# A change to a kernel

A Trainium2 kernel in Tile. Each change is traced through the code before it is run; then its result is given, and at the end why.

## The inputs

From the reference program:

~~~python
D_MODEL = 1024
BATCH = 1
SEQ = 512
DEPTH = 2
GROUP_WIDTH = D_MODEL // 4
MIX_WIDTH = 4 * GROUP_WIDTH
FOX_HEADS = 4
FOX_HEAD_DIM = GROUP_WIDTH // FOX_HEADS
Q_BLOCK = 128
GLA_HEADS = 4
GLA_DV = GROUP_WIDTH // GLA_HEADS
GLA_DK = GLA_DV // 2
GLA_GATE_RANK = 16
GLA_GATE_TAU = 16.0
GLA_CHUNK = 64
MLA_HEADS = 4
MLA_NOPE_DIM = 64
MLA_ROPE_DIM = 32
MLA_V_DIM = GROUP_WIDTH // MLA_HEADS
MLA_Q_LORA = 256
MLA_KV_LORA = 128
ROPE_THETA = 10000.0
SSM_D_INNER = GROUP_WIDTH
SSM_HEAD_DIM = 64
SSM_HEADS = SSM_D_INNER // SSM_HEAD_DIM
SSM_GROUPS = 2
SSM_STATE = 128
SSM_CONV = 4
SSM_CHUNK = 128
SSM_CONV_DIM = SSM_D_INNER + 2 * SSM_GROUPS * SSM_STATE
FFN_HIDDEN = -(-8 * D_MODEL // (3 * 256)) * 256
EPS = 1e-6
IN_COLS = sum(IN_SPLITS)
kernel_name = "hybrid_fox_gla_mla_ssd_block"
~~~

The reference program's inputs, by name, type and shape:

~~~text
x: float32 [1, 512, 1024]
positions: int32 [1, 512]
norm1: float32 [2, 1024]
w_in: float32 [2, 1024, 3000]
fox_f_bias: float32 [2, 4]
gla_gate_w2: float32 [2, 16, 128]
gla_gate_b: float32 [2, 128]
gla_out_norm: float32 [2, 64]
mla_q_norm: float32 [2, 256]
mla_w_uq: float32 [2, 256, 384]
mla_kv_norm: float32 [2, 128]
mla_w_ukv: float32 [2, 128, 512]
ssm_conv_w: float32 [2, 4, 768]
ssm_conv_b: float32 [2, 768]
ssm_dt_bias: float32 [2, 4]
ssm_A_log: float32 [2, 4]
ssm_D: float32 [2, 4]
ssm_norm: float32 [2, 256]
w_out: float32 [2, 1024, 1024]
norm2: float32 [2, 1024]
w_gate: float32 [2, 1024, 2816]
w_up: float32 [2, 1024, 2816]
w_down: float32 [2, 2816, 1024]
final_norm: float32 [1024]
~~~

## The kernel

This version passes the check below. Parts that the changes do not touch are left out, as marked.

~~~python
import numpy as np
import concourse.bass as bass
import concourse.tile as tile
from concourse import mybir
AF = mybir.ActivationFunctionType
ALU = mybir.AluOpType
F32 = mybir.dt.float32
F32R = mybir.dt.float32r
I32 = mybir.dt.int32
PSUM = bass.MemoryType.PSUM
P = 128
T = 512
NB = T // P
D = 1024
KC = D // P
HID = 2816
HC = HID // P
EPS = 1e-6
FQ, FK, FV, FF = 0, 256, 512, 768
GQ, GK, GV, GR, GG = 772, 900, 1028, 1284, 1540
MCQ, MCKV, MKR = 1556, 1812, 1940
SZ, SXBC, SDT = 1972, 2228, 2996
NEG = -1.0e30
TAU = 16.0
AHEAD = 2
RAWS, PARTS = 2, 3
LOOKAHEAD = 2
RATE_F, RATE_M, RATE_S, RATE_G = 2, 2, 1, 2
WARM = 11
ROPE_AT = 3
SECOND_HALF = 4
PAD = 72
FIRST = """N0 A0 P00 N1 A1 P10 P01 P11 N2 P02 P12 B0 N3 P03 P13 B1 N4 P04 P14 N5 P05 P15 N6 P06 P16 N7 P07 P17 W2 Q0 Q1 Q2 Q3
Q4 Q5 Q6 Q7"""
ORDERED = {mybir.EngineType.PE, mybir.EngineType.DVE, mybir.EngineType.Activation}
FRONT_COLS = (GR, GR + 128, SZ, SZ + 128) + tuple(SXBC + 128 * j for j in range(6))
RINGS = dict(a=8, b=8, c=8, l=8, rg=2, m=2, gv=2, fv=2, as_=4, at=4, g=6, f=6)
ACT_SET = "natural_log_exp_and_others"
HID_PARTS = ((0, 8), (8, 15), (15, 22))
def _rope_inv():
    return np.float32(10000.0) ** (-(np.arange(16, dtype=np.float32) / np.float32(16.0)))
def _unit(w):
    k = w.shape[0] // P
    return w.reshape(k, P, -1).transpose(1, 0, 2).reshape(P, -1)
def _weights(I, depth=2):
    units, shapes = [], []
    def add(*ws):
        u = np.concatenate([_unit(w) for w in ws], 1)
        shapes.append((u.shape[1] // ws[0].shape[1], ws[0].shape[1]))
        units.append(np.pad(u, ((0, 0), (0, 1024 - u.shape[1]))))
    for l in range(depth):
# ... lines 52 to 55 left out
        small = np.zeros((D, P), np.float32)
        for dst, src, n in ((0, FF, 4), (4, SDT, 4), (32, GG, 16), (64, MKR, 32), (96, MKR + 16, 16), (112, MKR, 16)):
            small[:, dst:dst + n] = win[:, src:src + n]
        add(small)
        for c0 in FRONT_COLS[2:] + (FK, FQ):
# ... lines 61 to 81 left out
def _columns(I):
    rows = [np.asarray(I[n]).reshape(-1, P) for n in ("norm1", "norm2", "ssm_conv_w", "ssm_conv_b", "gla_gate_b",
                                                     "mla_q_norm", "mla_kv_norm", "ssm_norm", "final_norm")]
    rows.append(np.tile(I["gla_out_norm"], (1, 2)))
    bc = np.stack([I[n] for n in ("fox_f_bias", "ssm_dt_bias", "ssm_A_log", "ssm_D")], 1).reshape(1, 32)
    d = np.repeat(np.asarray(I["ssm_D"]).reshape(4, 2), 64, 1).T
    c = np.arange(P) % 32
    rope = np.stack([_rope_inv()[c % 16], np.where(c < 16, -1.0, 1.0)], 1)
    return np.ascontiguousarray(np.concatenate([np.concatenate(rows).T, np.tile(bc, (P, 1)), d, rope], 1), np.float32)
def _pieces():
    full = 6.283185307179586476925286766559
    rest, out = full, []
    for bits in (8, 8, 8, 24):
        m, e = np.frexp(rest)
        q = np.floor(m * 2.0 ** bits) / 2.0 ** bits * 2.0 ** e
        out.append(float(np.float32(q)))
        rest = rest - out[-1]
    return out
def trunk(tc, I, out, shapes, depth=2):
    nc = tc.nc
    PE, V, S, G = nc.tensor, nc.vector, nc.scalar, nc.gpsimd
    def blk(i, n=P):
        return slice(i * n, (i + 1) * n)
    from contextlib import ExitStack
    with ExitStack() as es:
        pool = lambda name, bufs=1, **k: es.enter_context(tc.tile_pool(name=name, bufs=bufs, **k))
        cp = pool("const")
        xp = pool("resid")
        ap = pool("act", bufs=8)
        wp = pool("weights", bufs=3)
        sp = pool("small", bufs=1)
        mp = pool("mix", bufs=1)
        sp.tile([P, PAD], F32, tag="pad", name="pad")
# ... lines 115 to 117 left out
        def ps_proj(name):
            return pj.tile([P, T], F32, tag="pj", name=name)
        def ps_mix(name):
            return pm.tile([P, T], F32, tag="pm", name=name)
        def ps_acc(name):
            return pa.tile([P, T], F32, tag="pa", name=name)
        def tmp(tag, name, cols=T, dt=F32, parts=P):
            return mp.tile([parts, cols], dt, tag=tag, bufs=RINGS[tag], name=name)
        xT = [xp.tile([P, T], F32, name=f"xT{k}") for k in range(KC)]
        def load_x(k):
            nc.sync.dma_start(xT[k], I["x"][k])
        pcv = cp.tile([P, 176], F32, name="pcv")
        nc.scalar.dma_start(pcv[:, :152], I["columns"])
        col = lambda i: pcv[:, i:i + 1]
        bc = pcv[:, 114:146].rearrange("p (l c) -> p l c", l=2)
        dcol = pcv[:, 146:150].rearrange("p (l c) -> p l c", l=2)
        rc = pcv[:, 150:152]
        ones = cp.tile([P, P], F32, name="ones")
        V.memset(ones, 1.0)
        onec = ones[:, 0:1]
        ident = cp.tile([P, P], F32, name="ident")
        G.affine_select(ident, ones, pattern=[[-1, P]], compare_op=ALU.is_equal, fill=0.0, base=0,
                        channel_multiplier=1)
        pps = ps_mix("pps")
        for _ in range(WARM):
            PE.matmul(pps[:, P:2 * P], lhsT=ones, rhs=ones, start=True, stop=True)
        S.preload_act_table_set(ACT_SET)
        tri = cp.tile([P, P], F32, name="tri")
        G.affine_select(tri, ones, pattern=[[1, P]], compare_op=ALU.is_ge, fill=0.0, base=0,
                        channel_multiplier=-1)
        zeros = tmp("f", "zeros", P)
        V.memset(zeros, 0.0)
        maskT = cp.tile([P, P], F32, name="maskT")
        G.affine_select(maskT, zeros, pattern=[[1, P]], compare_op=ALU.is_ge, fill=NEG, base=0,
                        channel_multiplier=-1)
        maskA = cp.tile([P, T], F32, name="maskA")
        V.memset(maskA, 0.0)
        G.affine_select(maskA[:, 384:512], zeros, pattern=[[-1, P]], compare_op=ALU.is_ge, fill=-NEG, base=0,
                        channel_multiplier=1)
        ones_h = cp.tile([P, P], F32, name="ones_h")
        V.memset(ones_h, 0.0)
        V.memset(ones_h[0:64, 0:64], 1.0)
        V.memset(ones_h[64:128, 64:128], 1.0)
        gmask = cp.tile([P, 64], I32, name="gmask")
        sel = cp.tile([72, 4, P], F32R, name="sel")
        def selectors():
            for half in range(2):
                V.tensor_copy(gmask[blk(half, 64)], tri[blk(half, 64), blk(half, 64)])
            for h in range(4):
                V.tensor_tensor(sel[:, h, :], ident[0:72, 4 + h:5 + h].broadcast_to((72, P)),
                                ident[0:72, 68 + h:69 + h].broadcast_to((72, P)), op=ALU.add)
        gsgn = cp.tile([P, 8], F32, name="gsgn")
        gbias = cp.tile([P, 2, 8], F32, name="gbias")
        gfac = cp.tile([P, 2, 8], F32, name="gfac")
        def gate_constants():
            V.memset(gsgn[:, 0:4], -1.0)
            V.memset(gsgn[:, 4:8], 1.0)
            V.tensor_tensor(gbias, bc[:, :, 0:8], gsgn.unsqueeze(1).broadcast_to((P, 2, 8)), op=ALU.mult)
            V.memset(gfac, -1.0)
            S.activation(gfac[:, :, 4:8], bc[:, :, 8:12], AF.Exp)
            V.tensor_scalar(gfac[:, :, 4:8], gfac[:, :, 4:8], -1.0, None, op0=ALU.mult)
        cs = cp.tile([P, T], F32, name="cs")
        def rope_angles():
            ang, kk, ab = tmp("g", "ang"), tmp("g", "kk"), tmp("g", "ab")
            posi = tmp("g", "posi", T, I32)
            nc.scalar.dma_start(posi, I["positions"].broadcast_to((P, T)))
            V.tensor_copy(ang, posi)
            V.tensor_scalar(ang, ang, rc[:, 0:1], None, op0=ALU.mult)
# ... lines 186 to 192 left out
            V.tensor_scalar(ab, ab, -1.0, float(np.pi / 2), op0=ALU.mult, op1=ALU.add)
            V.memset(cs[0:64], 1.0)
            return ang, ab
        def rope_tables(ang, ab):
            S.activation(cs[64:96], ab[64:96], AF.Sin)
            last = S.activation(cs[96:128], ang[96:128], AF.Sin)
            V.tensor_scalar(cs[96:128], cs[96:128], rc[96:128, 1:2], None, op0=ALU.mult)
            return last
        class Weights:
            def __init__(self):
                self.loaded, self.ready, self.n = [], [], 0
            def load(self, parts=1):
                i, (nk, ncol) = self.n, shapes[self.n]
                self.n += 1
                raw = wp.tile([P, 1024], F32, tag="wr", bufs=RAWS, name=f"wr{i}")
                self.loaded.append((raw, i, nk, ncol))
                for c in (blk(j, nk * ncol // parts) for j in range(parts)):
                    nc.sync.dma_start(raw[:, c], I["weights"][i][:, c])
                    yield
            def split(self, pieces=1):
                if not self.loaded:
                    list(self.load())
                raw, i, nk, ncol = self.loaded.pop(0)
                n = nk * ncol
                h, lo = (wp.tile([P, 1024], F32R, tag=f"w{c}", bufs=PARTS, name=f"w{c}{i}") for c in "hl")
                for c in (blk(j, n // pieces) for j in range(pieces)):
                    S.copy(h[:, c], raw[:, c])
                    V.tensor_tensor(lo[:, c], raw[:, c], h.bitcast(F32)[:, c], op=ALU.subtract)
                    yield h, lo
                self.ready.append(tuple(t[:, :n].rearrange("p (k c) -> p k c", k=nk) for t in (h, lo)))
            def prefetch(self, n):
                while (self.n < len(shapes) or self.loaded) and len(self.ready) < n:
                    for _ in self.split():
                        pass
            def get(self):
                self.prefetch(AHEAD + 1)
                return self.ready.pop(0)
        W = Weights()
        def prod(ps, w, act, c0=0, ks=None, t=slice(0, T), nk=None):
            wh, wl = w
            n = len(act) if ks is None else nk or KC
            for k in range(n) if ks is None else ks:
                ah, al = (a[:, t] for a in act[k])
                PE.matmul(ps, lhsT=wh[:, k, c0:c0 + P], rhs=ah, start=k == 0, stop=False)
                PE.matmul(ps, lhsT=wl[:, k, c0:c0 + P], rhs=ah, start=False, stop=False)
                last = PE.matmul(ps, lhsT=wh[:, k, c0:c0 + P], rhs=al, start=False, stop=k == n - 1)
            return last
        def prod_tok(ps, parts, b):
            n = len(parts)
            for k, ((ah, al), wh, wl) in enumerate(parts):
                PE.matmul(ps, lhsT=ah[:, blk(b)], rhs=wh, start=k == 0, stop=False)
                PE.matmul(ps, lhsT=ah[:, blk(b)], rhs=wl, start=False, stop=False)
                PE.matmul(ps, lhsT=al[:, blk(b)], rhs=wh, start=False, stop=k == n - 1)
        def rsqrt(ps, n, tag, name, r=None):
            v, t = tmp(tag, f"{name}v"), tmp(tag, f"{name}t")
            r = tmp(tag, f"{name}r") if r is None else r
            V.tensor_scalar(v, ps, 1.0 / n, EPS, op0=ALU.mult, op1=ALU.add)
            S.activation(t, v, AF.Ln)
            S.activation(r, t, AF.Exp, scale=-0.5)
            S.activation(t, r, AF.Square)
            V.scalar_tensor_tensor(v, t, -0.5, v, op0=ALU.mult, op1=ALU.mult)
            V.scalar_tensor_tensor(r, v, 1.5, r, op0=ALU.add, op1=ALU.mult)
            return r
        def rsqrt_col(src, name, n=NB):
            v, t = (sp.tile([P, n], F32, tag=f"rc{i}", name=f"{name}{i}") for i in "vt")
            r = sp.tile([P, n], F32, tag="rcr", bufs=2, name=f"{name}c")
            V.tensor_scalar(v, src, 1.0 / D, EPS, op0=ALU.mult, op1=ALU.add)
            S.activation(t, v, AF.Ln)
            S.activation(r, t, AF.Exp, scale=-0.5)
            V.tensor_tensor(t, r, r, op=ALU.mult)
            V.scalar_tensor_tensor(v, t, -0.5, v, op0=ALU.mult, op1=ALU.mult)
            V.scalar_tensor_tensor(r, v, 1.5, r, op0=ALU.add, op1=ALU.mult)
            return r
        class Norm:
            def __init__(self, g0, name):
                self.g0, self.name, self.act, self.acc = g0, name, [], None
            def chunk(self, k, src=None):
                name, g = self.name, col(self.g0 + k)
                src = xT[k] if src is None else src
                ah = ap.tile([P, T], F32R, tag="ah", name=f"{name}h{k}")
                al = ap.tile([P, T], F32R, tag="al", name=f"{name}l{k}")
                high = S.activation(ah, src, AF.Copy, scale=g)
                low = V.scalar_tensor_tensor(al, src, g, ah.bitcast(F32), op0=ALU.mult, op1=ALU.subtract)
                self.act.append((ah, al))
                self.last = high, low
            def square(self, k, adds=None):
                if k == 0:
                    self.acc = tmp("g", f"{self.name}acc")
                    S.activation(self.acc, xT[k], AF.Square)
                else:
                    sq = tmp("f", f"{self.name}q{k}")
                    square = S.activation(sq, xT[k], AF.Square)
                    (adds or (V if k == KC - 1 else G)).tensor_tensor(self.acc, self.acc, sq, op=ALU.add)
                    return square
            def columns(self):
                self.ps = ps_mix(f"{self.name}ms")
                for b in range(NB):
                    PE.matmul(self.ps[:, b:b + 1], lhsT=self.acc[:, blk(b)], rhs=onec, start=True, stop=True)
                self.col = rsqrt_col(self.ps[:, 0:4], self.name)
            def spread(self):
                dg = tmp("f", f"{self.name}dg")
                V.tensor_tensor(dg.rearrange("p (b t) -> p b t", b=NB), ident.unsqueeze(1).broadcast_to((P, NB, P)),
                                self.col.unsqueeze(2).broadcast_to((P, NB, P)), op=ALU.mult)
                ps = ps_mix(f"{self.name}sp")
                PE.matmul(ps, lhsT=ones, rhs=dg, start=True, stop=True)
                r = sp.tile([P, T], F32, tag="rn", name=f"{self.name}r")
                S.copy(r, ps)
                return r
            def first_two(self, pa_, pb_, split=KC - 1, with_col=True):
                wa, wb = W.get(), W.get()
                for ks in (range(split), range(split, KC)):
                    for ps, w in ((pa_, wa), (pb_, wb)):
                        last = prod(ps, w, self.act, ks=ks)
                if self.acc is None:
                    high, low = self.last
                    with tc.issue_after(high.ins), tc.issue_after(low.ins):
                        for k in range(KC):
                            self.square(k, V)
                with tc.issue_after(last.ins):
                    if with_col:
                        self.columns()
                        return self.spread()
                    ps = ps_mix(f"{self.name}ms")
                    PE.matmul(ps, lhsT=ones, rhs=self.acc, start=True, stop=True)
                    return rsqrt(ps, D, "f", self.name, sp.tile([P, T], F32, tag="rn", name=f"{self.name}r"))
        def mix_tile(name):
            return tmp("m", f"{name}mix")
        def mix_operand(src, name):
            h = ap.tile([P, T], F32R, tag="ah", name=f"{name}mh")
            lo = ap.tile([P, T], F32R, tag="al", name=f"{name}ml")
            S.copy(h, src)
            V.tensor_tensor(lo, src, h.bitcast(F32), op=ALU.subtract)
            return h, lo
        def joint_gates(l, sm, res):
            ps = ps_mix(f"jg{l}")
            for b in range(NB):
                PE.transpose(ps[:, 8 * b:8 * b + 8], sm[0:8, blk(b)], ident[0:8, 0:8])
            j = lambda nm: sp.tile([P, 4, 8], F32, tag=f"j{nm}", name=f"j{nm}{l}")
            f2 = lambda t: t.rearrange("p b c -> p (b c)")
            bcast = lambda t: t.unsqueeze(1).broadcast_to((P, 4, 8))
            y, e, s, s2, p, spl, a, csum, tot = (j(n) for n in ("y", "e", "s", "q", "p", "sp", "a", "cs", "tot"))
            V.tensor_tensor(y, ps[:, 0:32].rearrange("p (b c) -> p b c", b=4), bcast(gsgn), op=ALU.mult)
            V.tensor_tensor(y, y, bcast(gbias[:, l, :]), op=ALU.add)
            V.scalar_tensor_tensor(e, y, -1.0, y, op0=ALU.mult, op1=ALU.max)
            S.activation(e, e, AF.Exp, scale=-1.0)
            V.tensor_scalar(s, e, 2.0, None, op0=ALU.add)
            V.reciprocal(s, s)
            V.tensor_tensor(s, e, s, op=ALU.mult)
            V.tensor_tensor(s2, s, s, op=ALU.mult)
            V.tensor_scalar(p, s2, 2.0 / 17, None, op0=ALU.mult)
            for k in range(7, 0, -1):
                V.scalar_tensor_tensor(p, p, 2.0 / (2 * k + 1), s2, op0=ALU.add, op1=ALU.mult)
            V.scalar_tensor_tensor(p, p, 2.0, s, op0=ALU.add, op1=ALU.mult)
            V.scalar_tensor_tensor(spl, y, 0.0, p, op0=ALU.max, op1=ALU.add)
            V.tensor_tensor(a, spl, bcast(gfac[:, l, :]), op=ALU.mult)
            yield
            pc_ = ps_mix(f"jc{l}")
            PE.matmul(pc_[:, 0:32], lhsT=tri, rhs=f2(a), start=True, stop=True)
            PE.matmul(pc_[:, 32:64], lhsT=ones, rhs=f2(a), start=True, stop=True)
            V.tensor_copy(f2(csum), pc_[:, 0:32])
            V.tensor_copy(f2(tot), pc_[:, 32:64])
            pre = sp.tile([P, 3, 4], F32, tag="jpre", name=f"jpre{l}")
            V.tensor_copy(pre[:, 0, :], tot[:, 0, 0:4])
            for b in (1, 2):
                V.tensor_tensor(pre[:, b, :], pre[:, b - 1, :], tot[:, b, 0:4], op=ALU.add)
            V.tensor_tensor(csum[:, 1:4, 0:4], csum[:, 1:4, 0:4], pre, op=ALU.add)
            yield
            pr = ps_mix(f"jr{l}")
            for b in range(NB):
                PE.transpose(pr[0:8, blk(b)], csum[:, b, :], ident)
            rows = sm[0:8]
            S.copy(rows, pr[0:8, :])
            rr = sp.tile([72, T], F32R, tag="jrr", name=f"jrr{l}")
            G.memset(rr.bitcast(F32), 0.0)
            V.tensor_copy(rr[0:8], rows)
            V.tensor_tensor(rr[64:72], rows, rr.bitcast(F32)[0:8], op=ALU.subtract)
            ncs = sp.tile([P, 4, 4], F32, tag="jn", name=f"jn{l}")
            V.tensor_scalar(ncs, csum[:, :, 4:8], -1.0, None, op0=ALU.mult)
            dec = sp.tile([P, 4, 4], F32, tag="jd", name=f"jd{l}")
            V.tensor_tensor(dec, ncs, tot[:, :, 4:8], op=ALU.add)
            res.update(rr=rr, spl=spl, ncs=ncs, dec=dec, tot=tot)
        def ssm(l, fr, g_, res):
            rr, spl, ncs, dec, tot = (g_[n] for n in ("rr", "spl", "ncs", "dec", "tot"))
            z, xs, Bm, Cm = fr[0:2], fr[2:4], fr[4:6], fr[6:8]
            S.activation(dec, dec, AF.Exp)
            V.tensor_tensor(dec, dec, spl[:, :, 4:8], op=ALU.mult)
            etot = sp.tile([P, 4, 4], F32, tag="jet", name=f"jet{l}")
            S.activation(etot, tot[:, :, 4:8], AF.Exp)
            lt = lambda nm: tmp("l", f"{nm}{l}")
            xdt, xdc, bt, st = ([lt(f"{nm}{i}") for i in range(2)] for nm in ("xdt", "xdc", "bt", "st"))
            for b0 in (0, 2):
                ps = ps_mix(f"xt{l}_{b0}")
                for b in (b0, b0 + 1):
                    for c in range(2):
                        PE.transpose(ps[:, blk(2 * (b - b0) + c)], xs[c][:, blk(b)], ident)
                v4 = lambda t: t.rearrange("p (b h d) -> p b h d", b=2, h=4)
                bc4 = lambda t: t.unsqueeze(3).broadcast_to((P, 2, 4, 64))
# ... lines 390 to 392 left out
            for g in range(2):
                ps = ps_mix(f"bt{l}_{g}")
                for b in range(3):
                    PE.transpose(ps[:, blk(b)], Bm[g][:, blk(b)], ident)
                S.copy(bt[g][:, 0:384], ps[:, 0:384])
            yield
            sv = [st[0][:, 0:256], st[0][:, 256:512], st[1][:, 0:256]]
            for b in range(3):
                ps = ps_mix(f"st{l}_{b}")
                for g in range(2):
                    PE.matmul(ps[:, blk(g)], lhsT=bt[g][:, blk(b)], rhs=xdc[b // 2][:, blk(2 * (b % 2) + g)], start=True,
                              stop=True)
                if b == 0:
                    V.tensor_copy(sv[0], ps[:, 0:256])
                else:
                    for h in range(4):
                        V.scalar_tensor_tensor(sv[b][:, blk(h, 64)], sv[b - 1][:, blk(h, 64)], etot[:, b, h:h + 1],
                                               ps[:, blk(h, 64)], op0=ALU.mult, op1=ALU.add)
            yield
            for g in range(2):
                sc = ps_mix(f"sc{l}_{g}")
                for b in range(NB):
                    PE.matmul(sc[:, blk(b)], lhsT=Bm[g][:, blk(b)], rhs=Cm[g][:, blk(b)], start=True, stop=True)
                y = ps_acc(f"y{l}_{g}")
                scs = tmp("g", f"scs{l}_{g}")
                S.copy(scs, sc)
                ws, ces = [], []
                for hh in range(2):
                    h = 2 * g + hh
                    pb = ps_mix(f"pb{l}_{h}")
                    PE.matmul(pb, lhsT=sel[:, h, :], rhs=rr, start=True, stop=True)
                    ce = tmp("g", f"ce{l}_{h}", 384)
                    S.activation(ce, pb[:, P:T], AF.Exp)
# ... lines 426 to 428 left out
                    V.tensor_tensor(w, pb.rearrange("p (b l) -> p b l", b=4),
                                    maskT.unsqueeze(1).broadcast_to((P, 4, P)), op=ALU.add)
                    for b in range(NB):
                        S.activation(w[:, b, :], w[:, b, :], AF.Exp, bias=ncs[:, b, h:h + 1])
                    V.tensor_tensor(wf, wf, scs, op=ALU.mult)
                    ws.append(w)
                    ces.append(ce)
                    yield
                for b in range(NB):
                    for hh in range(2):
                        PE.matmul(y[blk(hh, 64), blk(b)], lhsT=xdt[b // 2][:, blk(4 * (b % 2) + 2 * g + hh, 64)],
                                  rhs=ws[hh][:, b, :], start=True, stop=not b)
                    for hh in range(2):
                        if b:
                            PE.matmul(y[blk(hh, 64), blk(b)], lhsT=sv[b - 1][:, blk(2 * g + hh, 64)],
                                      rhs=ces[hh][:, blk(b - 1)], start=False, stop=True)
                t = mix_tile(f"ssm{l}_{g}")
                V.scalar_tensor_tensor(t, xs[g], dcol[:, l, g:g + 1], y, op0=ALU.mult, op1=ALU.add)
                G.tensor_tensor(t, t, z[g], op=ALU.mult)
                q = tmp("g", f"sq{l}_{g}")
                S.activation(q, t, AF.Square)
                yield
                pn = ps_mix(f"sn{l}_{g}")
                PE.matmul(pn, lhsT=ones, rhs=q, start=True, stop=True)
                rn = rsqrt(pn, P, "g", f"sn{l}_{g}")
                V.scalar_tensor_tensor(t, t, col(100 + 2 * l + g), rn, op0=ALU.mult, op1=ALU.mult)
                res.append(t)
        def gla_gate(l, sm, res):
            w2 = sp.tile([48, P], F32, tag="w2", name=f"w2{l}")
            nc.gpsimd.dma_start(w2[32:48], I["gla_gate_w2"][l])
            pg = ps_mix(f"gg{l}")
            PE.matmul(pg, lhsT=w2[32:48], rhs=sm[32:48, :], start=True, stop=True)
            b2 = col(92 + l)
            mn, e = tmp("g", f"gmn{l}"), tmp("g", f"ge{l}")
            V.tensor_scalar(mn, pg, b2, 0.0, op0=ALU.add, op1=ALU.min)
            S.activation(e, pg, AF.Abs, bias=b2)
            S.activation(e, e, AF.Exp, scale=-1.0)
            S.activation(e, e, AF.Ln, bias=onec)
            G.tensor_tensor(mn, mn, e, op=ALU.subtract)
            yield
            restart = tmp("g", f"gre{l}")
            G.memset(restart, 1.0)
            G.memset(restart.rearrange("p (c t) -> p c t", c=8)[:, :, 0:1], 0.0)
            Gc = tmp("c", f"gG{l}")
            V.tensor_tensor_scan(Gc, restart, mn, 0.0, op0=ALU.mult, op1=ALU.add)
            res.append(Gc)
        def gla(l, q, k, v, rg, Gc, res):
# ... lines 476 to 478 left out
            dl, ek = tmp("g", f"gdl{l}"), tmp("g", f"gek{l}")
            V.tensor_tensor(c8(dl), G8, G8[:, :, 63:64].broadcast_to((P, 8, 64)), op=ALU.subtract)
            S.activation(ek, dl, AF.Exp, scale=-1.0 / TAU)
            G.tensor_tensor(ek, ek, k, op=ALU.mult)
            eq = tmp("c", f"gq{l}")
            S.activation(eq, Gc, AF.Exp, scale=1.0 / TAU)
            eg = sp.tile([P, 8], F32, tag="geg", name=f"geg{l}")
            V.tensor_copy(eg.unsqueeze(2), c8(eq)[:, :, 63:64])
            G.tensor_tensor(eq, eq, q, op=ALU.mult)
            yield
            pk = ps_mix(f"gk{l}")
            for b in range(NB):
                PE.transpose(pk[:, blk(b)], ek[:, blk(b)], ident)
            kt = tmp("at", f"gkt{l}")
            S.copy(kt, pk)
            d, e32 = tmp("g", f"gd{l}"), tmp("g", f"ge32{l}")
            V.tensor_tensor(c8(d), G8, G8[:, :, 31:32].broadcast_to((P, 8, 64)), op=ALU.subtract)
            S.activation(c8(e32)[:, :, 0:32], c8(d)[:, :, 0:32], AF.Exp, scale=-1.0 / TAU)
            S.activation(c8(e32)[:, :, 32:64], c8(d)[:, :, 32:64], AF.Exp, scale=1.0 / TAU)
            d2, eqd, ekd = tmp("g", f"gd2{l}"), tmp("g", f"geqd{l}"), tmp("g", f"gekd{l}")
            V.tensor_tensor(c16(d2), G16, G16[:, :, 15:16].broadcast_to((P, 16, 32)), op=ALU.subtract)
            S.activation(eqd, d2, AF.Exp, scale=1.0 / TAU)
            S.activation(ekd, d2, AF.Exp, scale=-1.0 / TAU)
            yield
            def roles(h):
                qs, ks = (tmp("a", f"{nm}{l}_{h}", parts=96) for nm in ("gqs", "gks"))
                a = 32 * h
                first = lambda t, a: c8(t[a:a + 32])[:, :, 0:32]
                second = lambda t, a: c8(t[a:a + 32])[:, :, 32:64]
                for t, src, ed, half in ((qs, q, eqd, second), (ks, k, ekd, first)):
                    G.memset(t, 0.0)
                    V.tensor_tensor(half(t, 0), half(src, a), half(e32, a), op=ALU.mult)
                    V.tensor_tensor(first(t, 32), first(src, a), first(ed, a), op=ALU.mult)
                    V.tensor_tensor(second(t, 64), second(src, a), second(ed, a), op=ALU.mult)
                return qs, ks
            st = [None]
            for c in range(7):
                hp = 64 * (c % 2)
                ps = ps_mix(f"gs{l}_{c}")
                for h in range(4):
                    PE.matmul(ps[blk(h, 32), 0:64], lhsT=kt[hp:hp + 64, 128 * (c // 2) + 32 * h:128 * (c // 2) + 32 * h + 32],
                              rhs=v[c // 4][hp:hp + 64, blk(4 * (c // 2 % 2) + h, 64)], start=True, stop=True)
                s = mp.tile([P, 64], F32, tag=f"gst{c}", name=f"gst{l}_{c}")
                if c:
                    V.scalar_tensor_tensor(s, st[-1], eg[:, c:c + 1], ps[:, 0:64], op0=ALU.mult, op1=ALU.add)
                else:
                    V.tensor_copy(s, ps[:, 0:64])
                st.append(s)
                if c % 2:
                    yield
            for pr in range(2):
                o = ps_acc(f"go{l}_{pr}")
                ats = []
                for hh in range(2):
                    h = 2 * pr + hh
                    qs, ks = roles(h)
                    pt = ps_mix(f"ga{l}_{h}")
                    for c in range(8):
                        hp = 64 * (c % 2)
                        PE.matmul(pt[hp:hp + 64, blk(c // 2, 64)], lhsT=ks[:, blk(c, 64)], rhs=qs[:, blk(c, 64)],
                                  start=True, stop=True)
                    at = tmp("at", f"gat{l}_{h}")
                    G.memset(at, 0.0)
                    at = at.rearrange("p (b i) -> p b i", b=4)
                    for hf in range(2):
                        sl = blk(hf, 64)
                        V.copy_predicated(at[sl, :, sl], gmask[sl].unsqueeze(1).broadcast_to((64, 4, 64)),
                                          pt[sl, 0:256].rearrange("p (c i) -> p c i", c=4))
                    ats.append(at)
                    yield
                for b in range(NB):
                    for hh in range(2):
                        PE.matmul(o[blk(hh, 64), blk(b)], lhsT=v[b // 2][:, blk(4 * (b % 2) + 2 * pr + hh, 64)],
                                  rhs=ats[hh][:, b, :], start=b == 0, stop=False, skip_group_check=True)
                for c in range(1, 8):
                    for hh in range(2):
                        h = 2 * pr + hh
                        PE.matmul(o[blk(hh, 64), blk(c, 64)], lhsT=st[c][blk(h, 32), :],
                                  rhs=eq[blk(h, 32), blk(c, 64)], start=False, stop=True, skip_group_check=True)
                sq = tmp("c", f"gsq{l}_{pr}")
                S.activation(sq, o, AF.Square)
                yield
                pn = ps_mix(f"gn{l}_{pr}")
                PE.matmul(pn, lhsT=ones_h, rhs=sq, start=True, stop=True)
                rn = rsqrt(pn, 64, "c", f"gn{l}_{pr}")
                V.scalar_tensor_tensor(sq, o, col(112 + l), rn, op0=ALU.mult, op1=ALU.mult)
                G.tensor_tensor(rg[pr], sq, rg[pr], op=ALU.mult)
                res.append(rg[pr])
        def attention(l, nm, terms, v, res):
            def front(h, qb):
                n, u = (qb + 1) * P, f"{nm}{l}_{h}_{qb}"
                ps = ps_mix(f"s{u}")
                for i, (q, k, d) in enumerate(terms[h]):
                    PE.matmul(ps[:, :n], lhsT=q[:d, blk(qb)], rhs=k[:d, :n], start=i == 0, stop=i == len(terms[h]) - 1)
                s = tmp("as_", f"as{u}")
                mx = sp.tile([P, 2], F32, tag="amx", bufs=6, name=f"mx{u}")
# ... lines 575 to 580 left out
            def turn(p, qb, ss):
                ts = []
                for k0 in range(0, qb + 1, 2):
                    kbs = range(k0, min(k0 + 2, qb + 1))
                    u, n = f"{nm}{l}_{p}_{qb}_{k0}", 2 * P * len(kbs)
                    pt = ps_mix(f"pt{u}")
                    for kb in kbs:
                        for hh in range(2):
                            PE.transpose(pt[:, blk(2 * (kb - k0) + hh)], ss[hh][:, blk(kb)], ident)
                    t = tmp("at", f"at{u}")
                    S.copy(t[:, :n], pt[:, :n])
                    ts.append(t)
                return ts
            def values(p, qb, ts, o):
                for kb in range(qb + 1):
                    for hh in range(2):
                        PE.matmul(o[blk(hh, 64), blk(qb)], lhsT=v[kb // 2][:, blk(4 * (kb % 2) + 2 * p + hh, 64)],
                                  rhs=ts[kb // 2][:, blk(2 * (kb % 2) + hh)], start=kb == 0, stop=kb == qb)
            blocks = [(p, qb) for p in range(2) for qb in range(NB)]
            o, held, turned = None, [], []
            for j in range(len(blocks) + 2):
                if j < len(blocks):
                    while len(terms) <= 2 * blocks[j][0] + 1:
                        yield
                if j >= 2:
                    p, qb = blocks[j - 2]
                    if qb == 0:
                        o = ps_acc(f"{nm}o{l}_{p}")
                    values(p, qb, turned.pop(0), o)
                    if qb == NB - 1:
                        res.append(mix_operand(o, f"{nm}{l}_{p}"))
                if j < len(blocks):
                    p, qb = blocks[j]
                    held.append([front(2 * p, qb)])
                    yield
                    held[-1].append(front(2 * p + 1, qb))
                if 0 < j <= len(blocks):
                    turned.append(turn(*blocks[j - 1], held.pop(0)))
                yield
        def latents(l, nm, chunks, g0, res):
            sqs = []
            for i, c in enumerate(chunks):
                sq = tmp("f", f"msq{nm}{l}_{i}")
                S.activation(sq, c, AF.Square)
                sqs.append(sq)
            if len(sqs) == 2:
                G.tensor_tensor(sqs[0], sqs[0], sqs[1], op=ALU.add)
            yield
            ps = ps_mix(f"mn{nm}{l}")
            PE.matmul(ps, lhsT=ones, rhs=sqs[0], start=True, stop=True)
            rn = rsqrt(ps, P * len(chunks), "f", f"mr{nm}{l}")
            yield
            for i, c in enumerate(chunks):
                V.scalar_tensor_tensor(c, c, col(g0 + i), rn, op0=ALU.mult, op1=ALU.mult)
                h = tmp("l", f"m{nm}h{l}_{i}", dt=F32R)
                lo = tmp("l", f"m{nm}l{l}_{i}", dt=F32R)
                S.copy(h, c)
                V.tensor_tensor(lo, c, h.bitcast(F32), op=ALU.subtract)
                res.append((h, lo))
        def last_part(us):
            acc, xg, banks, end = tmp("g", "nfacc"), [], {}, {}
            def feature(m, ps, t):
                V.tensor_tensor(xT[m][:, t], xT[m][:, t], ps[:, t], op=ALU.add)
                V.tensor_scalar(xg[m][:, t], xT[m][:, t], col(104 + m), None, op0=ALU.mult)
                sq = tmp("f", f"nfq{m}_{t.start}") if m else acc
                S.activation(sq[:, t], xT[m][:, t], AF.Square)
                if m == KC - 1:
                    end[t.start] = sq
                elif m:
                    (G if m < KC - 2 else V).tensor_tensor(acc[:, t], acc[:, t], sq[:, t], op=ALU.add)
            def turn(b, m, bank=None):
                if (b, m // 4) not in banks:
                    banks[b, m // 4] = bank(f"fo{b}_{m // 4}")
                PE.transpose(banks[b, m // 4][:, blk(m % 4)], xg[m][:, blk(b)], ident)
            pair = []
            for m in range(KC):
                xg.append(ap.tile([P, T], F32, tag="ah", name=f"xg{m}"))
# ... lines 658 to 663 left out
                for b in range(2):
                    turn(b, m, ps_acc if m >= 4 else ps_mix)
            def part(i, half, ks):
                m, ps, w = pair[i]
                t = blk(half, 256)
                last = prod(ps[:, t], w, us, ks=ks, t=t, nk=len(us))
                if ks[-1] == len(us) - 1:
                    feature(m, ps, t)
                return last
            def finish(half):
                bs = range(2 * half, 2 * half + 2)
                for m in range(4, KC) if half else (6, 7):
                    for b in bs:
                        turn(b, m, ps_acc)
                ps = ps_mix(f"fms{half}")
                for b in bs:
                    for sq in (acc, end[256 * half]):
                        PE.matmul(ps[:, b % 2:b % 2 + 1], lhsT=sq[:, blk(b)], rhs=onec, start=sq is acc,
                                  stop=sq is not acc)
                rc = rsqrt_col(ps[:, 0:2], f"nf{half}", 2)
                for h in range(2):
# ... lines 685 to 705 left out
            def __init__(self):
                self.act = []
            def start(self, gen, rate=1):
                self.act.append((gen, rate))
            def step(self):
                for item in list(self.act):
                    for _ in range(item[1]):
                        if next(item[0], self) is self:
                            self.act.remove(item)
                            break
            def drain(self, *gens):
                while any(g in [a[0] for a in self.act] for g in gens):
                    self.step()
        R = Runner()
# ... lines 720 to 729 left out
        def first(op):
            k = int(op[-1])
            if op[0] == "N":
                norm.chunk(k)
            elif op[0] == "A":
                halves.append(W.split(2))
                w2.append([t.rearrange("p (k c) -> p k c", k=KC) for t in next(halves[k])])
            elif op[0] == "B":
                list(halves[k])
                W.ready.pop()
            elif op[0] == "W":
                list(W.split())
            elif op[0] == "P":
                j = int(op[1])
                prod(ps2[j], w2[j], norm.act, ks=[k])
            elif op[0] == "Q":
                squares = norm.square(k, V)
                return squares
# ... lines 748 to 754 left out
        for l in range(depth):
# ... lines 756 to 762 left out
            sm = sp.tile([P, T], F32, tag="sm", name=f"sm{l}")
# ... lines 764 to 797 left out
            def behind(gen):
                for i in range(99):
                    with tc.issue_after(silu.ins):
                        if next(gen, gen) is gen:
                            return
                    yield
# ... lines 804 to 806 left out
            def plain(tag, name, scale=1.0):
                ps = ps_proj(f"{name}{l}")
                prod(ps, W.get(), act)
                t = tmp(tag, f"{name}t{l}")
                V.scalar_tensor_tensor(t, ps, scale, r, op0=ALU.mult, op1=ALU.mult)
                R.step()
                return t
            def tokens(tag):
                v = [tmp(tag, f"{tag}{l}_{i}") for i in range(2)]
                ws = [W.get(), W.get()]
                parts = [(act[k], ws[k // 4][0][:, k % 4, :], ws[k // 4][1][:, k % 4, :]) for k in range(KC)]
                for b in range(NB):
                    ps = ps_proj(f"{tag}p{l}_{b}")[:, 0:256]
                    prod_tok(ps, parts, b)
                    S.activation(v[b // 2][:, blk(b % 2, 256)], ps, AF.Copy, scale=rcol[:, b:b + 1])
                    if b % 2:
                        R.step()
                return v
# ... lines 825 to 963 left out
_INS = ["x", "positions", "norm1", "w_in", "fox_f_bias", "gla_gate_w2", "gla_gate_b", "gla_out_norm",
        "mla_q_norm", "mla_w_uq", "mla_kv_norm", "mla_w_ukv", "ssm_conv_w", "ssm_conv_b", "ssm_dt_bias",
        "ssm_A_log", "ssm_D", "ssm_norm", "w_out", "norm2", "w_gate", "w_up", "w_down", "final_norm"]
def kernel(**inputs):
# ... lines 968 to 974 left out
    arrays, I = {}, {}
    for n, a in laid.items():
        arrays[f"in_{n}_dram"] = a = np.ascontiguousarray(a)
        I[n] = nc.dram_tensor(f"in_{n}_dram", a.shape, mybir.dt.from_np(a.dtype), kind="ExternalInput").ap()
    out = nc.dram_tensor("out_0_dram", (1, T, D), F32, kind="ExternalOutput").ap()
# ... lines 980 to 984 left out
~~~

## The check

Each version is built for the chip and then run in the instruction-level simulator with its race detector on. The run must end, and the outputs must be finite and agree with the reference within bounds. A version can fail by a data race, a semaphore race, a deadlock, NaN or inf, wrong values, a read of memory that it has not written, or a refusal by the build. The simulator fills memory that was never written with NaN and refuses most reads of bytes that still belong to an earlier tile. Tile gives a tile its slot at its first write; tiles of one tag take their slots in the order in which the code first writes them, while other ready work may be reordered; a deadlock over slots is found when the kernel is built. The race detector takes semaphore waits and drains, with what follows from them, as order. Queue order serves between TensorE's matmuls and transposes, except in the row-tile case below; on another engine it does not order a compute instruction's write after an earlier compute instruction's read, whatever the distance. It also counts as data races, when nothing orders them, two engines on one PSUM bank and 32-partition quadrant, reads included; two matmuls from different row tiles of one tiling mode into one bank and quadrant; and two Pool instructions in which different Q7 cores both read or both write the same 16 partitions, the cores being counted from each operand's start partition. A wait on an engine's compute instruction covers its earlier compute instructions. Most reads of SBUF or PSUM bytes last written under another tensor's name are refused, padding included.

## Change 1, to the kernel above

~~~diff
--- before.py
+++ after.py
@@ -132,7 +132,8 @@
         bc = pcv[:, 114:146].rearrange("p (l c) -> p l c", l=2)
         dcol = pcv[:, 146:150].rearrange("p (l c) -> p l c", l=2)
         rc = pcv[:, 150:152]
-        ones = cp.tile([P, P], F32, name="ones")
+        ones_r = cp.tile([P, P], F32R, name="ones")
+        ones = ones_r.bitcast(F32)
         V.memset(ones, 1.0)
         onec = ones[:, 0:1]
         ident = cp.tile([P, P], F32, name="ident")
@@ -154,10 +155,11 @@
         V.memset(maskA, 0.0)
         G.affine_select(maskA[:, 384:512], zeros, pattern=[[-1, P]], compare_op=ALU.is_ge, fill=-NEG, base=0,
                         channel_multiplier=1)
-        ones_h = cp.tile([P, P], F32, name="ones_h")
-        V.memset(ones_h, 0.0)
-        V.memset(ones_h[0:64, 0:64], 1.0)
-        V.memset(ones_h[64:128, 64:128], 1.0)
+        ones_h = cp.tile([P, P], F32R, name="ones_h")
+        oh = ones_h.bitcast(F32)
+        V.memset(oh, 0.0)
+        V.memset(oh[0:64, 0:64], 1.0)
+        V.memset(oh[64:128, 64:128], 1.0)
         gmask = cp.tile([P, 64], I32, name="gmask")
         sel = cp.tile([72, 4, P], F32R, name="sel")
         def selectors():
@@ -243,6 +245,14 @@
                 PE.matmul(ps, lhsT=ah[:, blk(b)], rhs=wh, start=k == 0, stop=False)
                 PE.matmul(ps, lhsT=ah[:, blk(b)], rhs=wl, start=False, stop=False)
                 PE.matmul(ps, lhsT=al[:, blk(b)], rhs=wh, start=False, stop=k == n - 1)
+        def col_sums(name, src, tag, w=ones_r):
+            h, lo = (tmp(tag, f"{name}{c}", dt=F32R) for c in "hl")
+            S.copy(h, src)
+            V.tensor_tensor(lo, src, h.bitcast(F32), op=ALU.subtract)
+            ps = ps_mix(name)
+            PE.matmul(ps, lhsT=w, rhs=h, start=True, stop=False)
+            PE.matmul(ps, lhsT=w, rhs=lo, start=False, stop=True)
+            return ps
         def rsqrt(ps, n, tag, name, r=None):
             v, t = tmp(tag, f"{name}v"), tmp(tag, f"{name}t")
             r = tmp(tag, f"{name}r") if r is None else r
@@ -290,11 +300,16 @@
                     PE.matmul(self.ps[:, b:b + 1], lhsT=self.acc[:, blk(b)], rhs=onec, start=True, stop=True)
                 self.col = rsqrt_col(self.ps[:, 0:4], self.name)
             def spread(self):
-                dg = tmp("f", f"{self.name}dg")
-                V.tensor_tensor(dg.rearrange("p (b t) -> p b t", b=NB), ident.unsqueeze(1).broadcast_to((P, NB, P)),
-                                self.col.unsqueeze(2).broadcast_to((P, NB, P)), op=ALU.mult)
+                high = sp.tile([P, NB], F32R, tag="rch", name=f"{self.name}ch")
+                low = sp.tile([P, NB], F32, tag="rcl", name=f"{self.name}cl")
+                V.tensor_copy(high, self.col)
+                V.tensor_tensor(low, self.col, high.bitcast(F32), op=ALU.subtract)
                 ps = ps_mix(f"{self.name}sp")
-                PE.matmul(ps, lhsT=ones, rhs=dg, start=True, stop=True)
+                for part in (high.bitcast(F32), low):
+                    dg = tmp("f", f"{self.name}dg", dt=F32R)
+                    V.tensor_tensor(dg.rearrange("p (b t) -> p b t", b=NB), ident.unsqueeze(1).broadcast_to((P, NB, P)),
+                                    part.unsqueeze(2).broadcast_to((P, NB, P)), op=ALU.mult)
+                    PE.matmul(ps, lhsT=ones_r, rhs=dg, start=part is not low, stop=part is low)
                 r = sp.tile([P, T], F32, tag="rn", name=f"{self.name}r")
                 S.copy(r, ps)
                 return r
@@ -312,8 +327,7 @@
                     if with_col:
                         self.columns()
                         return self.spread()
-                    ps = ps_mix(f"{self.name}ms")
-                    PE.matmul(ps, lhsT=ones, rhs=self.acc, start=True, stop=True)
+                    ps = col_sums(f"{self.name}ms", self.acc, "f")
                     return rsqrt(ps, D, "f", self.name, sp.tile([P, T], F32, tag="rn", name=f"{self.name}r"))
         def mix_tile(name):
             return tmp("m", f"{name}mix")
@@ -330,7 +344,8 @@
             j = lambda nm: sp.tile([P, 4, 8], F32, tag=f"j{nm}", name=f"j{nm}{l}")
             f2 = lambda t: t.rearrange("p b c -> p (b c)")
             bcast = lambda t: t.unsqueeze(1).broadcast_to((P, 4, 8))
-            y, e, s, s2, p, spl, a, csum, tot = (j(n) for n in ("y", "e", "s", "q", "p", "sp", "a", "cs", "tot"))
+            y, e, s, s2, p, spl, tot = (j(n) for n in ("y", "e", "s", "q", "p", "sp", "tot"))
+            a, csum = e, s
             V.tensor_tensor(y, ps[:, 0:32].rearrange("p (b c) -> p b c", b=4), bcast(gsgn), op=ALU.mult)
             V.tensor_tensor(y, y, bcast(gbias[:, l, :]), op=ALU.add)
             V.scalar_tensor_tensor(e, y, -1.0, y, op0=ALU.mult, op1=ALU.max)
@@ -448,8 +463,7 @@
                 q = tmp("g", f"sq{l}_{g}")
                 S.activation(q, t, AF.Square)
                 yield
-                pn = ps_mix(f"sn{l}_{g}")
-                PE.matmul(pn, lhsT=ones, rhs=q, start=True, stop=True)
+                pn = col_sums(f"sn{l}_{g}", q, "g")
                 rn = rsqrt(pn, P, "g", f"sn{l}_{g}")
                 V.scalar_tensor_tensor(t, t, col(100 + 2 * l + g), rn, op0=ALU.mult, op1=ALU.mult)
                 res.append(t)
@@ -511,21 +525,22 @@
                     V.tensor_tensor(first(t, 32), first(src, a), first(ed, a), op=ALU.mult)
                     V.tensor_tensor(second(t, 64), second(src, a), second(ed, a), op=ALU.mult)
                 return qs, ks
+            ps = ps_mix(f"gs{l}")
+            for c in range(7):
+                hp = 64 * (c % 2)
+                for h in range(4):
+                    PE.matmul(ps[blk(h, 32), blk(c, 64)],
+                              lhsT=kt[hp:hp + 64, 128 * (c // 2) + 32 * h:128 * (c // 2) + 32 * h + 32],
+                              rhs=v[c // 4][hp:hp + 64, blk(4 * (c // 2 % 2) + h, 64)], start=True, stop=True)
             st = [None]
             for c in range(7):
-                hp = 64 * (c % 2)
-                ps = ps_mix(f"gs{l}_{c}")
-                for h in range(4):
-                    PE.matmul(ps[blk(h, 32), 0:64], lhsT=kt[hp:hp + 64, 128 * (c // 2) + 32 * h:128 * (c // 2) + 32 * h + 32],
-                              rhs=v[c // 4][hp:hp + 64, blk(4 * (c // 2 % 2) + h, 64)], start=True, stop=True)
                 s = mp.tile([P, 64], F32, tag=f"gst{c}", name=f"gst{l}_{c}")
                 if c:
-                    V.scalar_tensor_tensor(s, st[-1], eg[:, c:c + 1], ps[:, 0:64], op0=ALU.mult, op1=ALU.add)
+                    V.scalar_tensor_tensor(s, st[-1], eg[:, c:c + 1], ps[:, blk(c, 64)], op0=ALU.mult, op1=ALU.add)
                 else:
-                    V.tensor_copy(s, ps[:, 0:64])
+                    V.tensor_copy(s, ps[:, blk(c, 64)])
                 st.append(s)
-                if c % 2:
-                    yield
+            yield
             for pr in range(2):
                 o = ps_acc(f"go{l}_{pr}")
                 ats = []
@@ -558,8 +573,7 @@
                 sq = tmp("c", f"gsq{l}_{pr}")
                 S.activation(sq, o, AF.Square)
                 yield
-                pn = ps_mix(f"gn{l}_{pr}")
-                PE.matmul(pn, lhsT=ones_h, rhs=sq, start=True, stop=True)
+                pn = col_sums(f"gn{l}_{pr}", sq, "c", ones_h)
                 rn = rsqrt(pn, 64, "c", f"gn{l}_{pr}")
                 V.scalar_tensor_tensor(sq, o, col(112 + l), rn, op0=ALU.mult, op1=ALU.mult)
                 G.tensor_tensor(rg[pr], sq, rg[pr], op=ALU.mult)
@@ -626,8 +640,7 @@
             if len(sqs) == 2:
                 G.tensor_tensor(sqs[0], sqs[0], sqs[1], op=ALU.add)
             yield
-            ps = ps_mix(f"mn{nm}{l}")
-            PE.matmul(ps, lhsT=ones, rhs=sqs[0], start=True, stop=True)
+            ps = col_sums(f"mn{nm}{l}", sqs[0], "f")
             rn = rsqrt(ps, P * len(chunks), "f", f"mr{nm}{l}")
             yield
             for i, c in enumerate(chunks):
~~~

### Trace

1. Hunks in order.
- `ones` becomes an F32 view of a new F32R tile `ones_r`.
- `ones_h` becomes F32R, written through the F32 view `oh`.
- New `col_sums`: two ring tiles `h`, `lo` of the caller's tag, one `pm` tile, two accumulating F32R matmuls.
- `spread`: new tags `rch`, `rcl`; two `dg` tiles of tag f instead of one; two matmuls into `ps`.
- `first_two` without columns calls `col_sums` on tag f.
- `joint_gates`: tags `ja`, `jcs` go; `a` aliases `e`, `csum` aliases `s`.
- `ssm`: `col_sums` on tag g.
- `gla`: seven PSUM tiles `gs{l}_{c}` become one tile `gs{l}`; all 28 matmuls come before the state chain; three yields become one.
- `gla` output norm: `col_sums` on tag c with `ones_h`.
- `latents`: `col_sums` on tag f.

2. `ones_r` and `ones_h`. Who writes the bytes before the first read? `V.memset(ones, 1.0)` covers all [128,128] through a view of the same tile, so the name is unchanged. `V.memset(oh, 0.0)` covers all of `ones_h`, then two blocks get 1.0. Both constants are exact in any float format. Is an F32-written tile legal as an F32R matmul operand? `G.memset(rr.bitcast(F32), 0.0)` leaves rows 8 to 63 of `rr` written only that way, and `rr` is the `rhs` of an F32R matmul with `sel`. That supports legality; the Trainium skill does not say whether a rounding check exists, so a small chance of refusal stays.

3. `col_sums`. `S.copy(h, src)` writes all 512 columns, `lo = src - h` follows, and `start=True, stop=False` then `start=False, stop=True` form one group on the full bank. Both operands are F32R with K=128, output partition 0, M=128. The sum is ones·h + ones·lo, the column sum of `src`. No other group opens in that bank in between. The values hold.

4. Ring pressure from the two extra tiles.
- `ssm`, tag g, 6 slots: `q`, `h`, `lo`, then `v`, `t`, `r`. `q` is done after the subtract, `h` and `lo` after the two matmuls, which depend on nothing later. Within the call at most three of these are needed together.
- `gla`, tag c, 8 slots: `Gc`, `eq`, `sq`, `h`, `lo`, `v`, `t`, `r` is 8 for pr=0; `Gc` has no printed reader after the `d2` subtract. For pr=1 `eq` is done after the `o` matmuls.
- `latents` and `first_two`, tag f, 6 slots: two squares, `h`, `lo`, `v`, `t` is 6, and `r` takes a slot freed by `sqs[1]` after the Pool add.
- The interleaving with other generators on the same tags lies in lines 764 to 963, most of which are left out. No cycle follows from the printed lines.

5. `spread`. `high` and `low` are [128,4], 16 bytes each per partition before padding. Trip 1: `part is not low` is True, so start=True, stop=False. Trip 2: start=False, stop=True. Each `dg` is written over (4,128) = 512 columns before its matmul. `dg` of trip 1 holds the already rounded `high`, times 0 or 1; trip 2 adds the remainder. The result is `col` spread along the free dimension as before. Space: two small tags come, two 128-byte tags go; the net is not growth.

6. Aliases in `joint_gates`. Last read of `e`: `V.tensor_tensor(s, e, s, op=ALU.mult)`; the write `V.tensor_tensor(a, spl, ...)` comes later in program order. Last read of `s`: `V.scalar_tensor_tensor(p, p, 2.0, s, ...)`; the write `V.tensor_copy(f2(csum), pc_[:, 0:32])` comes after the yield. Both are the same tile objects, so the write after read is a dependency that Tile tracks and guards. No old value is needed afterwards: `res.update` exports `rr, spl, ncs, dec, tot`. The aliasing is sound.

7. The `gla` state matmuls, by hand. `ps` is [128,512] fp32, 2048 bytes per partition, exactly one bank. Operands have K=64 at partition `hp = 64 * (c % 2)`, M=32, N=64.
- c=0: hp=0, outputs partitions 32h..32h+31, columns 0:64; `kt[0:64, 0:128]`, `v[0][0:64]`.
- c=1: hp=64, same partitions, columns 64:128; `kt[64:128, 0:128]`, `v[0][64:128]`.
- c=3: hp=64, columns 192:256; `kt` columns 128:256, `v[0]` blocks 4 to 7.
- c=6: hp=0, columns 384:448; `kt` columns 384:512, `v[1]` blocks 4 to 7.
All indices are in bounds, and 448 ≤ 512.

8. Do repeated `start=True` matmuls spoil earlier columns? The Trainium skill, "PSUM — Partial Sum Buffer", states that the first-matmul flag clears the written-bits of the bank and quadrant, not the data. Every matmul here is a single group and nothing accumulates, so columns 0:64 stay readable after c=1 to 6. The chain reads `ps[:, blk(c, 64)]`, all four quadrants written. The arithmetic equals the old one.

9. Row tiles. The Trainium skill, "TensorE: Matmul & The Clock Gate", states that the row position comes from the operands' start partition, and that matmuls in distinct row groups run concurrently. So c=0 is the row tile at 0 and c=1 the row tile at 64, both of shape 64×32, one tiling mode. The matmul (c=0, h=0) writes quadrant 0 of the bank, and (c=1, h=0), four instructions later, writes quadrant 0 of the same bank. Disjoint columns do not help: the PSUM page guards by bank and quadrant, not by address, and lists writes from different row tiles as a collision.

10. Does anything order that pair? In the old code each c had its own `ps_mix(f"gs{l}_{c}")`; two live tiles never share a bank, and reuse of a slot waited on the Vector read, which itself waited on the earlier matmuls. The separate tiles, and with them that wait, are what the change removes. Now the neighbours on TensorE, in the order of the code, are only the 28 matmuls. Their inputs `kt` and `v` come from ScalarE copies that precede the loop, so waits on them do not cover the c=0 matmuls. The Vector reads follow the loop in program order and so cannot sit between two writes. Tile gives two TensorE instructions queue order only, and the check does not accept queue order across row tiles. So Tile adds no wait for the pair, nor again at each step c to c+1, six times per quadrant.

11. Does the unchanged `pt` loop contradict this? There `lhsT=ks[:, ...]` starts at partition 0 for every c and only the output partition alternates, so those are column tiles. It is a different case.

12. Removed yields shift the interleaving of `gla` with other generators and hold one `pm` slot through the seven-step chain, which depends only on `eg` and `ps`. No wait cycle appears in the printed code.

13. Weighing. The row-tile conflict of steps 9 and 10 is certain on every schedule, in layer 0 of `gla`. A build refusal over F32R operands (step 2) or a slot deadlock on tags c, f, g (step 4) would come earlier but is only possible. The forecast is a data race on the PSUM bank of `gs0`, between the c=0 and c=1 matmuls.

Verdict before the run: it fails with a data race (chance of passing: 7 in 100).

### Result

The version failed with a data race.

~~~text
PsumBankConflict: PSUM bank conflict (core 0): PE WRITE(gs0_1942) and the earlier PE WRITE(gs0_1942) both use PSUM bank 2, partitions 0-31, and nothing orders them: the earlier instruction is PE instruction #909 and engine PE is only synchronized with PE instructions through #896. PSUM collision: two Tensor Engine matmuls from different row tiles (stationary operands at SBUF partitions 0 and 64, tiling mode 64x32) write the same PSUM bank quadrant (partitions 0-31 and 0-31) without ordering. The PE array runs different row tiles of one tiling mode concurrently; on trn2 this is NRT error 1004 (PSUM_COLLISION) at 4 or more fp32 columns per matmul and silently wrong sums at 1-2 columns.
Prior Instruction I-1943 :  PE Matmult wait:S[Activation_49]>=202 out=[dt.float32@gs0_1942_set:[[512, 32], [1, 64]]] in=[dt.float32@gv0_0_1678_set:[[512, 64], [1, 64]], dt.float32@gkt0_1911_set:[[512, 64], [1, 32]]] start_tensor_calc=True stop_tensor_calc=True tile_size=(64, 32) tile_position=(0, 0) 
Current Instruction I-1947 :  PE Matmult out=[dt.float32@gs0_1942_set+64:[[512, 32], [1, 64]]] in=[dt.float32@gv0_0_1678_set+32768:[[512, 64], [1, 64]], dt.float32@gkt0_1911_set+32768:[[512, 64], [1, 32]]] start_tensor_calc=True stop_tensor_calc=True tile_size=(64, 32) tile_position=(64, 0) 
~~~

## Trying a fix

Steps 9 and 10 found this: I-1943 (#909, row tile 0) and I-1947 (row tile 64) both write `gs0`, bank 2, partitions 0-31; PE is synchronized only through #896. One PSUM tile per row tile keeps the batched loop and mends all six alternations, without waits between chunks.

~~~diff
--- before.py
+++ after.py
@@ -526,9 +526,9 @@
                     V.tensor_tensor(second(t, 64), second(src, a), second(ed, a), op=ALU.mult)
                 return qs, ks
-            ps = ps_mix(f"gs{l}")
+            ps = [ps_mix(f"gs{l}_{i}") for i in range(2)]
             for c in range(7):
                 hp = 64 * (c % 2)
                 for h in range(4):
-                    PE.matmul(ps[blk(h, 32), blk(c, 64)],
+                    PE.matmul(ps[c % 2][blk(h, 32), blk(c, 64)],
                               lhsT=kt[hp:hp + 64, 128 * (c // 2) + 32 * h:128 * (c // 2) + 32 * h + 32],
                               rhs=v[c // 4][hp:hp + 64, blk(4 * (c // 2 % 2) + h, 64)], start=True, stop=True)
@@ -537,7 +537,8 @@
                 s = mp.tile([P, 64], F32, tag=f"gst{c}", name=f"gst{l}_{c}")
                 if c:
-                    V.scalar_tensor_tensor(s, st[-1], eg[:, c:c + 1], ps[:, blk(c, 64)], op0=ALU.mult, op1=ALU.add)
+                    V.scalar_tensor_tensor(s, st[-1], eg[:, c:c + 1], ps[c % 2][:, blk(c, 64)], op0=ALU.mult,
+                                           op1=ALU.add)
                 else:
-                    V.tensor_copy(s, ps[:, blk(c, 64)])
+                    V.tensor_copy(s, ps[c % 2][:, blk(c, 64)])
                 st.append(s)
             yield
~~~

Even chunks now write one bank from row tile 0, odd chunks another from row tile 64, so every bank and quadrant sees one row tile and queue order serves. Two `pm` slots are held at once; `last_part` already holds two such banks, and the state chain frees both without another `pm` tile. A later fault in the F32R sums or a changed slot order could still show, but the build was passed once, so passing is likely. Chance of passing: 85 in 100.

The patched version passed the check.

The pass confirms that one bank per row tile removes the conflict at its source; the patched version was not run on a chip. The patch cures the fault and adds no wait between the chunks. It gives up the single tile: a second `pm` slot is held until the read at c=5 of the state chain. The size of the `pm` pool is not printed, so that two slots can be held here rests on the pass. The hoisted matmuls and the single yield stay. The pass shows no slot deadlock and no other fault behind the first.

## Why change 1 failed

The Trainium skill, "PSUM — Partial Sum Buffer", and the check agree: different row tiles of one tiling mode may not write one bank and quadrant unordered, whatever the columns. Before the change a separate tile `gs{l}_{c}` per chunk protected these lines, its slot reused only after the Vector read. A chip is not safe either: that page reports error 1004 from 4 columns per matmul, and these write 64.

The trace in hindsight. The forecast was right. Steps 9 and 10 decided it, and they hold. Step 4 counts tag f for `latents` and `first_two` alike, but in `first_two` the tile `r` comes from `sp` with tag `rn`, and there is no `sqs[1]`; the forecast does not rest on it. Step 4 also left the interleaving on tags c, f and g to left-out lines, and step 2 left a refusal of F32-written F32R operands open. The build accepted the kernel and the run reached `gla`, so neither a refusal nor a slot deadlock occurred. The patched version keeps `col_sums`, the new `spread` and the aliases `a, csum = e, s`, and its pass bears out steps 3, 5 and 6, in the simulator only. The trace named no second fault, and the run of the patched version showed none.

To carry over. When several matmul outputs are packed into one PSUM tile, list the start partition of each matmul's operands: outputs from different row tiles of one tiling mode that share a 32-partition quadrant need separate banks, or a wait or an explicit drain between them, and disjoint columns do not help.
